# A change to a kernel

A Trainium2 kernel in raw Bass. Each change is traced through the code before it is run; then its result is given, and at the end why.

## The inputs

From the reference program:

~~~python
D_MODEL = 1024
BATCH = 1
SEQ = 512
DEPTH = 2
GRID_W = 64
CTX_LEN = 256
MIX_WIDTH = D_MODEL
F_GROUPS = 4
F_CH = MIX_WIDTH // 2 // F_GROUPS
F_WIDTH = F_GROUPS * F_CH
H_DIFF = 4
DH = MIX_WIDTH // 2 // H_DIFF // 2
DV = 2 * DH
QK_WIDTH = H_DIFF * 2 * DH
ATT_WIDTH = H_DIFF * DV
F0 = 0
Q0 = F0 + F_WIDTH
K0 = Q0 + QK_WIDTH
V0 = K0 + QK_WIDTH
G0 = V0 + ATT_WIDTH
EVEN_IN = G0 + MIX_WIDTH
CONV_WIDTH = MIX_WIDTH
CONV_K = 3
ODD_IN = 4 * CONV_WIDTH
N_EVEN = (DEPTH + 1) // 2
N_ODD = DEPTH // 2
ROPE_BASE = 10000.0
Q_BLOCK = 128
EPS = 1e-6
ATTN_SCALE = DH ** -0.5
HEAD_DIM = 64
A_HEADS = 8
A_KV = 2
B_HEADS = 8
B_KV = 2
C_HEADS = 16
D_FF = 2816
WINDOW = 128
NA_KH = 8
NA_KW = 16
ROPE_THETA = 10000.0
EVEN_IN_2 = (A_HEADS + 2 * A_KV + B_HEADS + 2 * B_KV) * HEAD_DIM
EVEN_OUT = (A_HEADS + B_HEADS) * HEAD_DIM
ODD_IN_2 = 3 * C_HEADS * HEAD_DIM
ODD_OUT = C_HEADS * HEAD_DIM
NEG_INF = -1e30
_drawn_inputs = setup_inputs
def setup_inputs(seed=0):
    out = dict(first_inputs(seed))
    for name, value in second_inputs(seed + 1).items():
        if name != "x":
            out[name + "_2"] = value
    return out
def setup_inputs(seed=0):
    import zlib
    import numpy as np
    out = dict(_drawn_inputs(seed))
    spreads = {}
    factors = {'even_q_norm': 8.0,
     'even_k_norm': 8.0,
     'even_lambda_q1': 8.0,
     'even_subln': 6.927,
     'mix_norm_2': 2.692,
     'a_q_norm_2': 8.0,
     'a_k_norm_2': 8.0,
     'b_sink_2': 64.0,
     'c_rel_bias_2': 7.107}
    for name, (base, spread) in spreads.items():
        noise = np.random.default_rng([zlib.crc32(name.encode()), seed]).standard_normal(out[name].shape)
        drawn = base * np.exp(spread * noise) if base else spread * noise
        out[name] = __import__('jax').numpy.asarray(drawn.astype(out[name].dtype))
    for name, factor in factors.items():
        out[name] = (out[name] * factor).astype(out[name].dtype)
    return out
~~~

## The kernel

This version passes the check below. Parts that the changes do not touch are left out, as marked.

~~~python
import math
from contextlib import ExitStack
import concourse.bass as bass
from concourse import mybir
import numpy as np
P = 128
F32 = mybir.dt.float32
F32R = mybir.dt.float32r
ALU = mybir.AluOpType
ACT = mybir.ActivationFunctionType
AX = mybir.AxisListType
D = 1024
TOK = 512
CTX = 256
KEYS = TOK + CTX
DH = 64
# ... lines 17 to 19 left out
NA_KW = 16
# ... lines 21 to 42 left out
VEC = {}
# ... lines 44 to 47 left out
    VEC[_name] = _c
    _c += _n
NVEC = _c
SCALE = DH ** -0.5
CALLS = []
# ... lines 53 to 65 left out
def chunks_of(j):
    return [k for k in (j - 1, j, j + 1) if 0 <= k < 4]
BAND = [(j, k) for j in range(4) for k in chunks_of(j)]
def build(nc, wstream, vecs, lams, xt, ctxt, cmat, rope, dft, wmask, nmask, nbias, out):
    with ExitStack() as ctx:
# ... lines 71 to 77 left out
        ar = sb("ar", [P, 30720], F32R)
        x = sb("x", [P, KT, TOK])
        vec = sb("vec", [P, NVEC])
        mat = sb("mat", [P, 5, P])
        rt = sb("rt", [P, 4, TOK])
        tb = sb("tb", [P, 8, TOK])
        nb = sb("nb", [P, 5, TOK])
        par = sb("par", [P, 120])
        tiny = sb("tiny", [P, 64])
        still = sb("still", [P, 4])
        c_win = sb("c_win", [P, KT, 15])
        pb = ctx.enter_context(nc.psum_tensor("pb", [P, 8, 512], F32))
        ident, ones, bones, rot_axial, rot_1d = (mat[:, i, :] for i in range(5))
        sq = [nb[:, 0, :], nb[:, 1, :]]
        acc, sd, rstd = nb[:, 2, :], nb[:, 3, :], nb[:, 4, :]
        def area(off, a, b):
            return ar[:, off:off + a * b].rearrange("p (a b) -> p a b", a=a)
        def vcol(name, i=0):
            return vec[:, VEC[name] + i:VEC[name] + i + 1]
        HA = [area(0, KT, KEYS), area(KT * KEYS, KT, KEYS)]
        DFTN = [[area(14336 + 4096 * m + 2048 * s, 4, TOK) for s in range(2)] for m in range(2)]
        FAB = [[area(22528 + 2048 * b + 1024 * s, 4, 256) for s in range(2)] for b in range(2)]
        FU = [[area(26624 + 1024 * b + 512 * s, 1, TOK)[:, 0, :] for s in range(2)] for b in range(2)]
        DFTC = [area(28672 + 256 * s, 1, 256)[:, 0, :] for s in range(2)]
        KA = [area(14336 + 3072 * s, 4, KEYS) for s in range(2)]
        QA = [area(20480 + 2048 * s, 4, TOK) for s in range(2)]
        VA = [area(24576 + 3072 * s, 6, TOK) for s in range(2)]
        PTA = [area(3072 * s, 6, TOK) for s in range(2)]
        YA = [area(6144 + 4096 * s, KT, TOK) for s in range(2)]
        H = [area(4096 * s, KT, TOK) for s in range(2)]
        A_FFN = [area(8192 + JT * TOK * s, JT, TOK) for s in range(2)]
# ... lines 109 to 115 stand in the diff
        O_QK = [[[area(17408 + 2048 * b + 1024 * w + 512 * s, 1, TOK)[:, 0, :] for s in range(2)]
                 for w in range(2)] for b in range(2)]
        O_PT = [[ar[:, 21504 + 13 * P * (2 * b + s):21504 + 13 * P * (2 * b + s + 1)] for s in range(2)]
                for b in range(2)]
        O_P = [tb[:, :, :].rearrange("p a b -> p (a b)")[:, 3 * P * i:3 * P * (i + 1)] for i in range(6)]
        def pt_tiles(u, part):
            h, j = divmod(u, 4)
            k0, n = chunks_of(j)[0], len(chunks_of(j))
            first = j if j < 2 else j - 2
# ... lines 125 to 134 stand in the diff
        s_hi = sem("w_hi_split")
        s_still = sem("still_zero")
        s_split = sem("w_split")
        s_group = sem("groups_multiplied")
        s_ada = sem("ada_groups_multiplied")
        s_ev = sem("banks_evacuated")
        s_ld = {n: sem("loaded_" + n) for n in ("vec", "mat", "x", "ctx", "rope", "dft", "dftc", "x2", "wmask", "lams",
                                                 "nmask")}
# ... lines 143 to 154 left out
        s_vhi, s_vlo, s_vt = sem("v_hi"), sem("v_lo"), sem("v_turned")
# ... lines 156 to 159 left out
        s_zero = sem("band_corners_zeroed")
        s_lam = sem("lambda_exp")
        at = {n: sem("attn_" + n) for n in ("s", "mx", "e", "p", "t", "hi", "lo", "o", "ob", "osq", "oss", "oln", "ors",
                                            "y", "yhi", "ylo")}
        bt = {n: sem("attn2_" + n) for n in ("s", "mx", "e", "es", "r", "p", "t", "hi", "lo", "o", "yhi", "ylo")}
        ct = {n: sem("attn3_" + n) for n in ("s", "mx", "e", "p", "t", "hi", "lo", "o", "yhi", "ylo", "qk_hi", "bm")}
        ht = {n: sem("conv_" + n) for n in ("s", "yhi", "ylo")}
        ft = {n: sem("ffn_" + n) for n in ("s", "a", "ahi", "alo")}
        NORMS = ["n0", "n0c", "n1", "n2", "n3", "n4", "n5", "n6", "n7", "n8"]
        ns = {n: sem(f"norm_{n}") for n in ("sq", "acc", "ss", "ln", "rs", "t", "hi", "lo")}
# ... lines 170 to 177 left out
        FFN_X = {"ffn0": "n2", "ffn1": "n4", "ffn2": "n5", "ffn3": "n7"}
        FFN_NEXT = {"ffn0": "n3", "ffn1": "n5", "ffn2": "n6", "ffn3": "n8"}
        FFN_NUM = {"ffn0": 0, "ffn1": 1, "ffn2": 2, "ffn3": 3}
# ... lines 181 to 197 left out
        def _(sp):
            def free(seg, back, t=0):
# ... lines 200 to 202 left out
                else:
                    sp.wait_ge(s_split, t * RAW + (SPL0[seg] + back + 1))
# ... lines 205 to 219 left out
        def _(pool):
            pool.memset(still[:, :], 0.0).then_inc(s_still, 1)
            pool.wait_ge(s_still, 1)
            def split(g, n, t=0, guard=True):
                j = n % RAW
                pool.wait_ge(s_raw[j], t * 16 + 16 * (g // RAW + 1))
                if guard:
                    pool.wait_ge(s_group, t * RAW + (n - SPLIT + 1))
                pool.tensor_tensor(still[:, 0:1], still[:, 1:2], still[:, 2:3], ALU.add)
                pool.tensor_scalar(w_hi[:, n % SPLIT, :], raw[:, j, :], 1.0, 1.0, ALU.mult, ALU.mult)\
                    .then_inc(s_hi, 1)
                pool.wait_ge(s_hi, t * RAW + (n + 1))
                pool.tensor_tensor(w_lo[:, n % SPLIT, :], raw[:, j, :], w_hi[:, n % SPLIT, :].bitcast(F32),
                                   ALU.subtract).then_inc(s_split, 1)
            masks = rt[:, 0:3, :].rearrange("p a b -> p (a b)")
            biases = rt[:, 2:4, :].rearrange("p a b -> p (a b)")
            def bias_mask(u):
                h, j = divmod(u, 4)
                cs = chunks_of(j)
                n, first, at_mask = P * len(cs), (cs[0] - j + 1) * P, BAND.index((j, cs[0])) * P
                if j == 0:
                    pool.wait_ge(s_nb[h % 2], 16 * (h // 2 + 1))
                if u >= 6:
                    pool.wait_ge(ct["t"], u - 5)
                b0 = 256 + 384 * (h % 2) + first
                pool.tensor_tensor(O_P[u % 6][:, 0:n], biases[:, b0:b0 + n], masks[:, at_mask:at_mask + n],
                                   ALU.add).then_inc(ct["bm"], 1)
            for seg, groups in SEGMENTS:
# ... lines 248 to 268 stand in the diff
                if seg == "odd2_qk":
                    pool.wait_ge(s_ld["nmask"], 16)
                    pool.wait_ge(ns["lo"], norm0("n6", "lo") + KT)
                    for b in range(2):
                        for part in range(2):
                            pool.tensor_scalar(O_PT[b][part][:, 6 * P:7 * P], ident, 0.0, 0.0, ALU.mult, ALU.mult)\
                                .then_inc(s_zero, 1)
                    for i in range(3):
                        split(g0 + i, n0 + i)
# ... lines 278 to 290 left out
        def _(pe):
# ... lines 292 to 395 left out
            def qk_extra(c):
# ... lines 397 to 401 left out
                if roped:
                    seg, m = CALLS[c][:2]
# ... lines 404 to 449 left out
            def scores_a(u, m):
# ... lines 451 to 454 left out
                rows = slice(64 * m, 64 * m + 64)
# ... lines 456 to 506 left out
            two_groups(TILE0["even_out"], SPL0["even_out"], lambda b, k: YA[b][:, k, :],
                       lambda k: pe.wait_ge(at["ylo"], k + 1))
# ... lines 509 to 520 left out
            for m in range(8):
                bank_free(TILE0["odd_out"] + m)
                group(m % 4, SPL0["odd_out"] + m, lambda b, k: YO[b][:, k, :],
                      (lambda k: pe.wait_ge(ht["ylo"], k + 1)) if m == 0 else None)
            def ffn(name):
                n0, t0, norm, i = SPL0[name], TILE0[name], FFN_X[name], FFN_NUM[name]
# ... lines 527 to 544 left out
            for m in range(12):
                tile_no = TILE0["even2"] + m
# ... lines 547 to 549 left out
                        qk_extra(12 + m - 1)
                    if m >= 9:
                        qk_extra(18 + m - 9)
                group(m % 4, SPL0["even2"] + m, lambda b, k: H[b][:, k, :], h_ready("n3") if m == 0 else None,
                      middle=extras)
                if m in (7, 8):
                    pe.wait_ge(s_ev, tile_no)
                    for t in range(4):
# ... lines 558 to 621 stand in the diff
                pe.wait_ge(s_ev, TILE0["odd2_v"])
                for i in range(4):
                    n = SPL0["odd2_v"] + 4 * half + i
                    arrived(n)
                    for kk in range(2):
                        k = 2 * i + kk
                        if half == 0:
                            pe.wait_ge(ns["lo"], norm0("n6", "lo") + k + 1)
                        for t in range(4):
                            for q, (a, b) in enumerate(PASSES):
                                mm = pe.matmul(pb[:, 4 * half + t, :], H[a][:, k, t * P:(t + 1) * P],
# ... lines 633 to 635 left out
            def scores_c(u):
                h, j = divmod(u, 4)
                if u >= 3:
                    pe.wait_ge(ct["mx"], u - 2)
                pe.wait_ge(s_ev, TILE0["odd2_qk"] + 2 * (h // 2) + 2)
                rows = slice(64 * (h % 2), 64 * (h % 2) + 64)
                lo, hi = chunks_of(j)[0], chunks_of(j)[-1] + 1
                qq, kk = O_QK[(h // 2) % 2]
                for i, (a, b) in enumerate(PASSES):
                    mm = pe.matmul(pb[:, C_BANKS[u % 3], 0:(hi - lo) * P], qq[a][rows, j * P:(j + 1) * P],
                                   kk[b][rows, lo * P:hi * P], start=(i == 0), stop=(i == 2))
                mm.then_inc(ct["s"], 1)
            def turn_c(u):
                pe.wait_ge(ct["p"], u + 1)
                if u >= 2:
                    pe.wait_ge(ct["lo"], u - 1)
                for c in range(len(chunks_of(u % 4))):
# ... lines 653 to 658 stand in the diff
                    pe.wait_ge(ct["lo"], 4 * h + 4)
                    if h >= 1:
# ... lines 661 to 667 stand in the diff
                                   start=(c == 0 and i == 0), stop=(c == 3 and i == 2))
                if c == 3:
                    mm.then_inc(ct["o"], 1)
            def qk_piece(n):
                m, piece = divmod(n, 4)
                if piece == 0:
                    pe.wait_ge(s_ev, TILE0["odd2_qk"] + (m - 1 if m > 1 else -4))
                    arrived(SPL0["odd2_qk"] + m)
                for k in (2 * piece, 2 * piece + 1):
                    for i, (a, b) in enumerate(PASSES):
# ... lines 678 to 693 left out
            for m in range(8):
                bank_free(TILE0["odd2_out"] + m)
                group(m % 4, SPL0["odd2_out"] + m, lambda b, k: O_VY[b][:, k, :],
                      (lambda k: pe.wait_ge(ct["ylo"], 2 * k + 2)) if m == 0 else None)
            ffn("ffn3")
        @block.scalar
        def _(act):
            act.dma_start(vec[:, :], vecs).then_inc(s_ld["vec"], 16)
# ... lines 702 to 708 left out
            def norm_rstd(norm, bank=7, n=TOK, dst=rstd):
# ... lines 710 to 715 left out
                act.activation(dst[:, 0:n], sd[:, 0:n], ACT.Exp, scale=-0.5).then_inc(ns["rs"], 1)
            def norm_hi(norm, k, dst, t_in, shift=None):
                act.wait_ge(ns["t"], norm0(norm, "t") + k + 1)
                if shift is None:
                    act.activation(dst, t_in, ACT.Copy).then_inc(ns["hi"], 1)
# ... lines 721 to 812 left out
            for u in range(19):
# ... lines 814 to 816 left out
                if u < 16:
                    for m in range(2):
# ... lines 819 to 821 left out
                        act.activation(pbuf(u)[:, m * KEYS:(m + 1) * KEYS],
                                       pb[:, 4 + 2 * m:6 + 2 * m, :].rearrange("p a b -> p (a b)")[:, 0:KEYS],
                                       ACT.Exp, bias=tiny[:, 16 + 2 * (u % 2) + m:17 + 2 * (u % 2) + m],
                                       accum_out=tiny[:, 20 + 2 * (u % 2) + m:21 + 2 * (u % 2) + m])\
# ... lines 826 to 849 left out
            def next_norm(norm, m, evacuated):
                act.wait_ge(s_ev, evacuated)
                if norm in LATER:
# ... lines 853 to 855 left out
                    act.activation(tile(H[0], m), xtile(m), ACT.Copy, scale=scale).then_inc(ns["hi"], 1)
# ... lines 857 to 861 left out
            def hi_tiles(norm, shift=None, permute=False):
                for k in range(KT):
                    act.wait_ge(ns["t"], norm0(norm, "t") + k + 1)
                    dst, src = H[0][:, k, :], tb[:, k % 2, :]
                    if permute:
                        dst, src = col_order(dst), by_column(src)
                    if shift is None:
                        act.activation(dst, src, ACT.Copy).then_inc(ns["hi"], 1)
                    else:
                        act.activation(dst, src, ACT.Identity, bias=par[:, shift + k:shift + k + 1])\
                            .then_inc(ns["hi"], 1)
            tail("n1", TILE0["even_out"])
            hi_tiles("n1", 56)
            with act.Fori(0, 8) as t:
# ... lines 876 to 878 left out
                act.activation(tile(YO[0], t), tb[:, 6, :], ACT.Copy).then_inc(ht["yhi"], 1)
# ... lines 880 to 894 left out
            dest = {0: E_Q[0][0][:, 0, :], 1: E_Q[0][0][:, 1, :], 2: E_Q[0][0][:, 2, :], 3: E_Q[0][0][:, 3, :],
                    4: E_K[0][0], 5: E_K[1][0], 8: E_Q[1][0][:, 0, :], 9: E_Q[1][0][:, 1, :],
                    10: E_Q[1][0][:, 2, :], 11: E_Q[1][0][:, 3, :]}
            c = 12
            for m in range(12):
                if m not in (6, 7):
                    act.wait_ge(s_group, SPL0["even2"] + m + 1)
                    if CALLS[c][2] is not None:
                        qk_square(c, m % 4)
                    qk_rest(c, dest[m])
# ... lines 905 to 946 stand in the diff
            ffn("ffn1")
            ffn("ffn2")
            hi_tiles("n6", permute=True)
            for half in range(2):
                for t in range(4):
                    act.wait_ge(s_group, SPL0["odd2_v"] + 4 * half + 4)
                    act.activation(O_VY[0][:, 4 * half + 1:4 * half + 5, t * P:(t + 1) * P],
                                   pb[:, 4 * half + t, :].rearrange("p (a b) -> p a b", a=4), ACT.Copy)\
                        .then_inc(s_vhi, 1)
# ... lines 956 to 970 left out
            for u in range(64 + 7):
                if u % 4 == 3 and (u + 5) // 4 < 16:
                    qk_hi((u + 5) // 4)
                if 3 <= u < 67:
# ... lines 975 to 978 left out
                    if v in (0, 4):
                        act.wait_ge(s_zero, 4 + 2 * (v // 4) + 2)
                    cs = len(chunks_of(v % 4))
                    act.activation(pt_tiles(v, 0), pb[:, CT_BANKS[v % 2], 0:cs * P]
                                   .rearrange("p (a b) -> p a b", a=cs), ACT.Copy).then_inc(ct["hi"], 1)
                if u < 64:
                    h, j = divmod(u, 4)
                    p = O_P[u % 6][:, 0:P * len(chunks_of(j))]
                    act.wait_ge(ct["mx"], u + 1)
                    act.activation(p, p, ACT.Exp, bias=tiny[:, 8 + u % 4:9 + u % 4],
                                   accum_out=tiny[:, 12 + u % 4:13 + u % 4]).then_inc(ct["e"], 1)
                    if j == 3 and h + 2 < 16:
                        load_bias(h + 2)
                if u >= 7 and (u - 7) % 4 == 3:
                    h = (u - 7) // 4
                    rows = slice(64 * (h % 2), 64 * (h % 2) + 64)
                    act.wait_ge(ct["o"], h + 1)
                    act.activation(O_VY[0][rows, h // 2, :], pb[rows, 7, :], ACT.Copy).then_inc(ct["yhi"], 1)
# ... lines 997 to 1003 left out
        def _(dve):
            chain = [0]
            def link(ins):
                chain[0] += 1
                ins.then_inc(s_dve, 1)
                dve.wait_ge(s_dve, chain[0])
# ... lines 1010 to 1031 left out
            for which in range(2):
# ... lines 1033 to 1036 left out
                ins = dve.scalar_tensor_tensor(par[:, 16 + 8 * which:24 + 8 * which],
# ... lines 1038 to 1049 left out
                    dve.tensor_tensor(dst_lo, t_buf, dst_hi, ALU.subtract).then_inc(ns["lo"], 1)
# ... lines 1051 to 1078 left out
            for m in range(6):
# ... lines 1080 to 1085 left out
                if 1 <= m < 5:
                    g = m - 1
                    for half in range(2):
                        dve.wait_ge(s_fab_hi, 2 * g + half + 1)
                        dst = [FAB[g % 2][s][:, 2 * half:2 * half + 2, :].rearrange("p a b -> p (a b)")
# ... lines 1091 to 1157 left out
            for u in range(19):
# ... lines 1159 to 1164 left out
                if 1 <= u <= 16:
                    v = u - 1
                    for half in range(2):
                        cols = slice((v % 4) * P, (v % 4) * P + P)
# ... lines 1169 to 1221 left out
            def norm_tiles(norm, scale, shift=None, permute=False):
                dve.wait_ge(ns["rs"], norm0(norm, "rs") + 1)
                for k in range(KT + 1):
                    if k < KT:
                        norm_now(norm, k, x[:, k, :], rstd, scale(k), tb[:, k % 2, :])
                    if k >= 1:
                        q = k - 1
                        lo, hi, t_in = H[1][:, q, :], H[0][:, q, :].bitcast(F32), tb[:, q % 2, :]
                        if permute:
                            lo, hi, t_in = col_order(lo), col_order(hi), by_column(t_in)
# ... lines 1232 to 1239 left out
            with dve.Fori(0, 8) as t:
# ... lines 1241 to 1245 left out
                n0, t0 = SPL0["odd_in"], TILE0["odd_in"]
                dve.wait_ge(s_group, t * 4 + (n0 + 1))
                dve.tensor_copy(tb[:, 0, :], pb[:, 0, :]).then_inc(s_ev, 1)
                dve.wait_ge(s_group, t * 4 + (n0 + 2))
                dve.wait_ge(s_ev, t * 4 + (t0 + 1))
                dve.tensor_tensor(padded[:, 1:TOK + 1], tb[:, 0, :], pb[:, 1, :], ALU.mult).then_inc(s_ev, 1)
# ... lines 1252 to 1257 left out
                dve.wait_ge(s_group, t * 4 + (n0 + 3))
                dve.tensor_tensor(tb[:, 2, :], tb[:, 1, :], pb[:, 2, :], ALU.mult).then_inc(s_ev, 1)
                dve.wait_ge(ht["s"], t + 1)
                dve.wait_ge(s_ev, t * 4 + (t0 + 3))
                dve.tensor_tensor(tb[:, 6, :], tb[:, 2, :], tb[:, 3, :], ALU.mult).then_inc(s_ev, 1)
                dve.wait_ge(ht["yhi"], t + 1)
                dve.tensor_tensor(tile(YO[1], t), tb[:, 6, :], tile(YO[0], t).bitcast(F32), ALU.subtract)\
                    .then_inc(ht["ylo"], 1)
            chain[0] += 8 * LINKS
            tail("n2", "odd_out", 1, SPL0["odd_out"], TILE0["odd_out"], lambda m: par[:, 72 + m:73 + m])
            def ffn(name):
                n0, t0, i = SPL0[name], TILE0[name], FFN_NUM[name]
                dve.wait_ge(ns["rs"], norm0(FFN_X[name], "rs") + 1)
                with dve.Fori(0, JT // 2) as t:
                    for j in range(2):
                        dve.wait_ge(s_group, t * 4 + (n0 + 2 * j + 1))
                        dve.tensor_tensor(tb[:, j, :], pb[:, 2 * j, :], rstd, ALU.mult).then_inc(s_ev, 1)
                        dve.wait_ge(s_group, t * 4 + (n0 + 2 * j + 2))
                        dve.tensor_tensor(tb[:, 4 + j, :], pb[:, 2 * j + 1, :], rstd, ALU.mult).then_inc(s_ev, 1)
# ... lines 1277 to 1287 left out
            dest = {m: [E_Q[0][s][:, m, :] for s in range(2)] for m in range(4)}
            dest.update({4: E_K[0], 5: E_K[1]})
            dest.update({8 + m: [E_Q[1][s][:, m, :] for s in range(2)] for m in range(4)})
            c = 12
            for m in range(12):
                dve.wait_ge(s_group, SPL0["even2"] + m + 1)
                if m in (6, 7):
                    dve.tensor_copy(tb[:, m, :], pb[:, m % 4, :]).then_inc(s_ev, 1)
                else:
                    qk_gain(c, m % 4)
# ... lines 1298 to 1360 stand in the diff
            def qk_lo(m):
                i, w = divmod(m, 2)
                dve.wait_ge(ct["qk_hi"], m + 1)
                dve.scalar_tensor_tensor(O_QK[i % 2][w][1], pb[:, m % 2, :], SCALE if w == 0 else 1.0,
                                         O_QK[i % 2][w][0].bitcast(F32), ALU.mult, ALU.subtract)\
                    .then_inc(s_ev, 1)
            qk_lo(0)
            qk_lo(1)
            for u in range(64 + 7):
                if u % 4 == 3 and (u + 5) // 4 < 16:
                    qk_lo((u + 5) // 4)
                if u < 64:
                    h, j = divmod(u, 4)
                    n = P * len(chunks_of(j))
                    p, mx = O_P[u % 6][:, 0:n], tiny[:, 8 + u % 4:9 + u % 4]
# ... lines 1376 to 1379 left out
                    dve.tensor_scalar(mx, tiny[:, 40 + u % 2:41 + u % 2], -1.0, None, ALU.mult)\
                        .then_inc(ct["mx"], 1)
                if 1 <= u < 65:
# ... lines 1383 to 1387 left out
                    dve.tensor_scalar(p, p, r, None, ALU.mult).then_inc(ct["p"], 1)
                if 3 <= u < 67:
                    v = u - 3
                    cs = len(chunks_of(v % 4))
                    dve.wait_ge(ct["hi"], v + 1)
                    dve.tensor_tensor(pt_tiles(v, 1), pb[:, CT_BANKS[v % 2], 0:cs * P]
                                      .rearrange("p (a b) -> p a b", a=cs), pt_tiles(v, 0).bitcast(F32),
                                      ALU.subtract).then_inc(ct["lo"], 1)
                if u >= 7 and (u - 7) % 4 == 3:
                    h = (u - 7) // 4
                    rows = slice(64 * (h % 2), 64 * (h % 2) + 64)
                    dve.wait_ge(ct["yhi"], h + 1)
                    dve.tensor_tensor(O_VY[1][rows, h // 2, :], pb[rows, 7, :], O_VY[0][rows, h // 2, :].bitcast(F32),
                                      ALU.subtract).then_inc(ct["ylo"], 1)
# ... lines 1402 to 1407 left out
def constants():
    f = np.float32
    ident, ones = np.eye(P, dtype=f), np.ones((P, P), f)
    head = np.kron(np.eye(2, dtype=f), np.ones((DH, DH), f))
# ... lines 1412 to 1421 left out
    half = DH // 2
# ... lines 1423 to 1444 left out
def kernel(**inputs):
# ... lines 1446 to 1487 left out
    def cols(v):
# ... lines 1489 to 1491 left out
    def rows(v):
# ... lines 1493 to 1504 left out
    for cc in range(NA_KW):
        for r in range(ROWS):
            first = 32 + (NA_KW - 1) - NA_KW - cc
# ... lines 1508 to 1522 left out
~~~

## The check

Each version is built for the chip and then run in the instruction-level simulator with its race detector on. The run must end, and the outputs must be finite and agree with the reference within bounds. A version can fail by a data race, a semaphore race, a deadlock, NaN or inf, wrong values, a read of memory that it has not written, or a refusal by the build. The simulator fills memory that was never written with NaN and refuses most reads of bytes that still belong to an earlier tile. The race detector takes semaphore waits and drains, with what follows from them, as order. Queue order serves between TensorE's matmuls and transposes, except in the row-tile case below; on another engine it does not order a compute instruction's write after an earlier compute instruction's read, whatever the distance. It also counts as data races, when nothing orders them, two engines on one PSUM bank and 32-partition quadrant, reads included; two matmuls from different row tiles of one tiling mode into one bank and quadrant; and two Pool instructions in which different Q7 cores both read or both write the same 16 partitions, the cores being counted from each operand's start partition. A wait on an engine's compute instruction covers its earlier compute instructions. Most reads of SBUF or PSUM bytes last written under another tensor's name are refused, padding included.

## Change 1, to the kernel above

~~~diff
--- before.py
+++ after.py
@@ -109,7 +109,8 @@
         YO = [area(8192 + 4096 * s, KT, TOK) for s in range(2)]
         E_Q = [[area(8192 + 6144 * g + 2048 * s, 4, TOK) for s in range(2)] for g in range(2)]
         E_K = [[area(8192 + 6144 * g + 4096 + 512 * s, 1, TOK)[:, 0, :] for s in range(2)] for g in range(2)]
-        E_V = [[area(8192 + 6144 * g + 5120 + 512 * s, 4, P) for s in range(2)] for g in range(2)]
+        E_VP = [[ar[:, o:o + 8 * P].rearrange("p (s k c) -> p s k c", s=2, k=4)
+                 for o in (8192 + 6144 * g + 5120, 20480 + 1024 * g)] for g in range(2)]
         E_PT = [[area(4096 * b + 2048 * s, 4, TOK) for s in range(2)] for b in range(2)]
         Y2 = [area(22528 + 4096 * s, KT, TOK) for s in range(2)]
         O_VY = [area(8192 + 4608 * s, 9, TOK) for s in range(2)]
@@ -125,10 +126,11 @@
             whole = O_PT[h % 2][part][:, first * P:(first + 12) * P].rearrange("p (k c) -> p k c", k=4)
             return whole[:, k0:k0 + n, (j - first) * P:(j - first + 1) * P]
         C_WIN = tb[:, 3, 0:KT * 14].rearrange("p (k c) -> p k c", k=KT)
-        S_BANKS = (4, 5, 0)
+        S_BANKS = ((0, 1), (4, 5))
+        T_BANKS = (3, 6, 7)
         C_BANKS = (4, 5, 3)
         CT_BANKS = (6, 2)
-        P_ROWS = (0, 1, 2, 4)
+        P_ROWS = ((0, 1), (2, 4), (5, 6))
         PASSES = ((0, 0), (0, 1), (1, 0))
         W = (w_hi, w_lo)
         s_raw = [sem(f"raw_loaded{i}") for i in range(RAW)]
@@ -248,21 +250,23 @@
                 if seg.startswith("ada"):
                     continue
                 g0, n0 = RAW0[seg], SPL0[seg]
+                if seg == "even2":
+                    for i in range(groups):
+                        split(g0 + i, n0 + i)
+                        if 2 <= i < 6:
+                            half = E_VP[(i - 2) // 2][i % 2]
+                            pool.memset(half.rearrange("p s k c -> p (s k c)").bitcast(F32), 0.0).then_inc(s_zero, 1)
+                    continue
                 if seg == "even2_out":
                     split(g0, n0)
                     split(g0 + 1, n0 + 1)
-                    for u in range(64):
-                        if u in (34, 38):
-                            b = (u - 34) // 4
-                            pool.wait_ge(bt["o"], 7 + b)
-                            for part in range(2):
-                                pool.tensor_scalar(E_PT[b][part][:, 1, 3 * P:4 * P], ident, 0.0, 0.0, ALU.mult,
-                                                   ALU.mult).then_inc(s_zero, 1)
-                        n = TOK if u < 32 else P * len(chunks_of(u % 4))
-                        p = tb[:, P_ROWS[u % 4], 0:n]
-                        pool.wait_ge(bt["r"], u + 1)
-                        pool.tensor_scalar(p, p, tiny[:, 44 + u % 4:45 + u % 4], 1.0, ALU.mult, ALU.mult)\
-                            .then_inc(bt["p"], 1)
+                    for w in range(32):
+                        n = TOK if w < 16 else P * len(chunks_of(w % 4))
+                        pool.wait_ge(bt["r"], w + 1)
+                        for side in range(2):
+                            p = tb[:, P_ROWS[w % 3][side], 0:n]
+                            pool.tensor_scalar(p, p, tiny[:, 40 + 2 * (w % 4) + side:41 + 2 * (w % 4) + side], 1.0,
+                                               ALU.mult, ALU.mult).then_inc(bt["p"], 1)
                     for i in range(2, groups):
                         split(g0 + i, n0 + i)
                     continue
@@ -558,64 +562,67 @@
                         mm = pe.transpose(pb[:, m - 3, t * P:(t + 1) * P], tb[:, m - 1, t * P:(t + 1) * P], ident)
                     mm.then_inc(s_vt, 1)
             qk_extra(21)
-            def unit_b(u):
-                return u // 32, (u % 32) // 8, (u % 8) // 4, u % 4
-            def scores_b(u):
-                g, i, s, j = unit_b(u)
-                if u >= 3:
-                    pe.wait_ge(bt["e"], u - 2)
-                rows = slice(64 * s, 64 * s + 64)
+            def pair_b(w):
+                return w // 16, (w % 16) // 4, w % 4
+            def scores_b(w):
+                g, i, j = pair_b(w)
+                if w >= 2:
+                    pe.wait_ge(bt["e"], 2 * (w - 2) + 2)
                 lo, hi = (0, 4) if g == 0 else (chunks_of(j)[0], chunks_of(j)[-1] + 1)
                 for q, (a, b) in enumerate(PASSES):
-                    mm = pe.matmul(pb[:, S_BANKS[u % 3], 0:(hi - lo) * P], E_Q[g][a][rows, i, j * P:(j + 1) * P],
-                                   E_K[g][b][rows, lo * P:hi * P], start=(q == 0), stop=(q == 2))
-                mm.then_inc(bt["s"], 1)
-            def turn_b(u):
-                g, i, s, j = unit_b(u)
-                pe.wait_ge(bt["p"], u + 1)
-                if u >= 2:
-                    pe.wait_ge(bt["lo"], u - 1)
-                n = 4 if g == 0 else len(chunks_of(j))
-                for c in range(n):
-                    mm = pe.transpose(pb[:, 6 + u % 2, c * P:(c + 1) * P], tb[:, P_ROWS[u % 4], c * P:(c + 1) * P],
-                                      ident)
-                mm.then_inc(bt["t"], 1)
-            GLOBAL = [(k, 0, 4) for k in range(4)]
-            BANDED = [(1, 0, 4), (0, 0, 2), (2, 1, 4), (3, 2, 4)]
-            def values_b(n):
-                head, c = divmod(n, 4)
-                g = head // 8
-                if c == 0:
-                    pe.wait_ge(bt["lo"], 4 * head + 4)
-                    if head >= 2:
-                        pe.wait_ge(bt["ylo"], head - 1)
-                    if g == 1:
-                        pe.wait_ge(s_zero, 2 * (head % 2) + 2)
-                k, q0, q1 = (BANDED if g else GLOBAL)[c]
-                for q, (a, b) in enumerate(PASSES):
-                    mm = pe.matmul(pb[:, 2 + head % 2, q0 * P:q1 * P], E_V[g][a][:, k, :],
-                                   E_PT[head % 2][b][:, k, q0 * P:q1 * P],
-                                   start=(c == 0 and q == 0), stop=(c == 3 and q == 2))
-                if c == 3:
+                    for side in range(2):
+                        rows = slice(64 * side, 64 * side + 64)
+                        mm = pe.matmul(pb[:, S_BANKS[w % 2][side], 0:(hi - lo) * P],
+                                       E_Q[g][a][rows, i, j * P:(j + 1) * P], E_K[g][b][rows, lo * P:hi * P],
+                                       start=(q == 0), stop=(q == 2))
+                        if q == 2:
+                            mm.then_inc(bt["s"], 1)
+            def turn_b(w):
+                g, i, j = pair_b(w)
+                for side in range(2):
+                    n = 2 * w + side
+                    pe.wait_ge(bt["p"], n + 1)
+                    if n >= 3:
+                        pe.wait_ge(bt["lo"], n - 2)
+                    for c in range(4 if g == 0 else len(chunks_of(j))):
+                        mm = pe.transpose(pb[:, T_BANKS[n % 3], c * P:(c + 1) * P],
+                                          tb[:, P_ROWS[w % 3][side], c * P:(c + 1) * P], ident)
+                    mm.then_inc(bt["t"], 1)
+            GLOBAL = [[(k, 2 * half, 2 * half + 2) for k in range(4)] for half in range(2)]
+            BANDED = [[(1, 0, 2), (0, 0, 2), (2, 1, 2)], [(2, 2, 4), (3, 2, 4), (1, 2, 3)]]
+            def values_b(half, side):
+                head = half // 2
+                g = head // 4
+                pe.wait_ge(bt["lo"], 4 * half + 2 + side + 1)
+                if side == 0 and half % 2 == 0 and head >= 1:
+                    pe.wait_ge(bt["ylo"], head)
+                pieces = (BANDED if g else GLOBAL)[half % 2]
+                for c, (k, q0, q1) in enumerate(pieces):
+                    for q, (a, b) in enumerate(PASSES):
+                        mm = pe.matmul(pb[:, 2, q0 * P:q1 * P], E_VP[g][a][:, side, k, :],
+                                       E_PT[side][b][:, k, q0 * P:q1 * P],
+                                       start=(side == 0 and c == 0 and q == 0),
+                                       stop=(side == 1 and c == len(pieces) - 1 and q == 2))
+                if side == 1:
                     mm.then_inc(bt["o"], 1)
             pe.wait_ge(s_ev, TILE0["even2"] + 12)
-            pe.wait_ge(s_vlo, 4)
+            pe.wait_ge(s_vlo, 6)
             pe.wait_ge(s_qlo, 17)
-            for u in range(64 + 8):
-                if u == 3:
+            for w in range(32 + 4):
+                if w == 1:
                     pe.wait_ge(s_qlo, 22)
-                if u < 64:
-                    scores_b(u)
-                if u >= 8:
-                    values_b(u - 8)
-                if 3 <= u < 67:
-                    turn_b(u - 3)
+                if w < 32:
+                    scores_b(w)
+                if 2 <= w < 34:
+                    turn_b(w - 2)
+                if w >= 4:
+                    values_b((w - 4) // 2, w % 2)
             for m in range(8):
                 bank_free(TILE0["even2_out"] + m)
                 if m == 2:
-                    pe.wait_ge(bt["ylo"], 16)
+                    pe.wait_ge(bt["ylo"], 8)
                 group(m % 4, SPL0["even2_out"] + m, lambda b, k: Y2[b][:, k, :],
-                      (lambda k: pe.wait_ge(bt["ylo"], 2 * k + 2)) if m == 0 else None)
+                      (lambda k: pe.wait_ge(bt["ylo"], k + 1)) if m == 0 else None)
             ffn("ffn1")
             ffn("ffn2")
             for half in range(2):
@@ -653,6 +660,7 @@
                     mm = pe.transpose(pb[:, CT_BANKS[u % 2], c * P:(c + 1) * P], O_P[u % 6][:, c * P:(c + 1) * P],
                                       ident)
                 mm.then_inc(ct["t"], 1)
+            WHOLE = [(1, 0, 4), (0, 0, 2), (2, 1, 4), (3, 2, 4)]
             def values_c(n):
                 h, c = divmod(n, 4)
                 if c == 0:
@@ -661,7 +669,7 @@
                         pe.wait_ge(ct["ylo"], h)
                     if h < 2:
                         pe.wait_ge(s_zero, 4 + 2 * h + 2)
-                k, q0, q1 = BANDED[c]
+                k, q0, q1 = WHOLE[c]
                 for i, (a, b) in enumerate(PASSES):
                     mm = pe.matmul(pb[:, 7, q0 * P:q1 * P], O_VY[a][:, h // 2 + 1, k * P:(k + 1) * P],
                                    O_PT[h % 2][b][:, (3 * k + q0) * P:(3 * k + q1) * P],
@@ -905,42 +913,47 @@
                     c += 1
                 if m in (8, 9):
                     act.wait_ge(s_vt, m - 7)
-                    act.activation(E_V[m - 8][0].rearrange("p a b -> p (a b)"), pb[:, m - 4, :], ACT.Copy)\
-                        .then_inc(s_vhi, 1)
+                    act.wait_ge(s_zero, 2 * (m - 7))
+                    for side in range(2):
+                        cols = slice(64 * side, 64 * side + 64)
+                        act.activation(E_VP[m - 8][0][:, side, :, cols],
+                                       pb[:, m - 4, :].rearrange("p (k c) -> p k c", k=4)[:, :, cols], ACT.Copy)\
+                            .then_inc(s_vhi, 1)
             act.wait_ge(s_qlo, 22)
             act.dma_start(tb[:, 3, 0:3 * P], wmask).then_inc(s_ld["wmask"], 16)
-            for u in range(64 + 8):
-                if 3 <= u < 67:
-                    v = u - 3
-                    head, j = v // 4, v % 4
-                    c0, cs = (0, 4) if v < 32 else (chunks_of(j)[0], len(chunks_of(j)))
-                    act.wait_ge(bt["t"], v + 1)
-                    if j == 0 and head >= 2:
-                        act.wait_ge(bt["o"], head - 1)
-                    act.activation(E_PT[head % 2][0][:, c0:c0 + cs, j * P:(j + 1) * P],
-                                   pb[:, 6 + v % 2, 0:cs * P].rearrange("p (a b) -> p a b", a=cs),
-                                   ACT.Copy).then_inc(bt["hi"], 1)
-                if u < 64:
-                    g, j = u // 32, u % 4
+            for w in range(32 + 5):
+                if w >= 8 and w % 4 == 0:
+                    head = (w - 8) // 4
+                    act.wait_ge(bt["o"], 2 * head + 2)
+                    act.activation(Y2[0][:, head, :], pb[:, 2, :], ACT.Copy).then_inc(bt["yhi"], 1)
+                if 2 <= w < 34:
+                    v = w - 2
+                    j = v % 4
+                    c0, cs = (0, 4) if v < 16 else (chunks_of(j)[0], len(chunks_of(j)))
+                    if v % 2 == 0 and v >= 4:
+                        act.wait_ge(bt["o"], v // 2 - 1)
+                    for side in range(2):
+                        n = 2 * v + side
+                        act.wait_ge(bt["t"], n + 1)
+                        act.activation(E_PT[side][0][:, c0:c0 + cs, j * P:(j + 1) * P],
+                                       pb[:, T_BANKS[n % 3], 0:cs * P].rearrange("p (a b) -> p a b", a=cs),
+                                       ACT.Copy).then_inc(bt["hi"], 1)
+                if w < 32:
+                    g, j = w // 16, w % 4
                     n = TOK if g == 0 else P * len(chunks_of(j))
-                    p = tb[:, P_ROWS[u % 4], 0:n]
-                    act.wait_ge(bt["mx"], u + 1)
-                    if u >= 4:
-                        act.wait_ge(bt["t"], u - 3)
-                    act.activation(p, pb[:, S_BANKS[u % 3], 0:n] if g == 0 else p, ACT.Exp,
-                                   bias=tiny[:, 8 + u % 4:9 + u % 4],
-                                   accum_out=tiny[:, 12 + u % 4:13 + u % 4]).then_inc(bt["e"], 1)
+                    act.wait_ge(bt["mx"], w + 1)
+                    if w >= 3:
+                        act.wait_ge(bt["t"], 2 * (w - 3) + 2)
+                    for side in range(2):
+                        p, col = tb[:, P_ROWS[w % 3][side], 0:n], 2 * (w % 4) + side
+                        act.activation(p, pb[:, S_BANKS[w % 2][side], 0:n] if g == 0 else p, ACT.Exp,
+                                       bias=tiny[:, 8 + col:9 + col], accum_out=tiny[:, 16 + col:17 + col])\
+                            .then_inc(bt["e"], 1)
                     if g == 1:
-                        h = 4 * ((u // 4) % 2) + (u % 32) // 8
-                        act.activation(tiny[:, 24 + u % 4:25 + u % 4], tiny[:, 8 + u % 4:9 + u % 4], ACT.Exp,
-                                       bias=vcol("sink", h)).then_inc(bt["es"], 1)
-                if u >= 8 and (u - 8) % 4 == 3:
-                    head = (u - 8) // 4
-                    g, i, s = head // 8, (head % 8) // 2, head % 2
-                    rows = slice(64 * s, 64 * s + 64)
-                    act.wait_ge(bt["o"], head + 1)
-                    act.activation(Y2[0][rows, 4 * g + i, :], pb[rows, 2 + head % 2, :], ACT.Copy)\
-                        .then_inc(bt["yhi"], 1)
+                        for side in range(2):
+                            h, col = 4 * side + (w % 16) // 4, 2 * (w % 4) + side
+                            act.activation(tiny[:, 24 + col:25 + col], tiny[:, 8 + col:9 + col], ACT.Exp,
+                                           bias=vcol("sink", h)).then_inc(bt["es"], 1)
             tail("n4", TILE0["even2_out"])
             act.dma_start(rt[:, 0:3, :].rearrange("p a b -> p (a b)")[:, 0:1280], nmask)\
                 .then_inc(s_ld["nmask"], 16)
@@ -1298,63 +1311,71 @@
                     qk_done(c, TILE0["even2"] + m + 1, *dest[m])
                     c += 1
                 if m in (8, 9):
-                    dve.wait_ge(s_vhi, 6 + m - 7)
-                    dve.tensor_tensor(E_V[m - 8][1].rearrange("p a b -> p (a b)"), pb[:, m - 4, :],
-                                      E_V[m - 8][0].rearrange("p a b -> p (a b)").bitcast(F32), ALU.subtract)\
-                        .then_inc(s_vlo, 1)
+                    for side in range(2):
+                        cols = slice(64 * side, 64 * side + 64)
+                        dve.wait_ge(s_vhi, 6 + 2 * (m - 8) + side + 1)
+                        dve.tensor_tensor(E_VP[m - 8][1][:, side, :, cols],
+                                          pb[:, m - 4, :].rearrange("p (k c) -> p k c", k=4)[:, :, cols],
+                                          E_VP[m - 8][0][:, side, :, cols].bitcast(F32), ALU.subtract)\
+                            .then_inc(s_vlo, 1)
             wm = tb[:, 3, 0:3 * P]
-            for u in range(64 + 8):
-                if u < 64:
-                    g, j = u // 32, u % 4
-                    mx = tiny[:, 8 + u % 4:9 + u % 4]
-                    dve.wait_ge(bt["s"], u + 1)
+            minus_sink = tiny[:, 48:56].rearrange("p (s i) -> p s i", s=2)
+            link(dve.tensor_scalar(tiny[:, 48:56], vec[:, VEC["sink"]:VEC["sink"] + 8], -1.0, None, ALU.mult))
+            for w in range(32 + 5):
+                if 1 <= w < 33:
+                    v = w - 1
+                    c = 2 * (v % 4)
+                    dve.wait_ge(bt["e"], 2 * v + 2)
+                    total = tiny[:, 16 + c:18 + c]
+                    if v >= 16:
+                        dve.wait_ge(bt["es"], 2 * (v - 16) + 2)
+                        b = 36 + 2 * (v % 2)
+                        link(dve.tensor_tensor(tiny[:, b:b + 2], total, tiny[:, 24 + c:26 + c], ALU.add))
+                        total = tiny[:, b:b + 2]
+                    dve.reciprocal(tiny[:, 40 + c:42 + c], total).then_inc(bt["r"], 1)
+                if w < 32:
+                    g, i, j, c = w // 16, (w % 16) // 4, w % 4, 2 * (w % 4)
+                    dve.wait_ge(bt["s"], 2 * w + 2)
+                    s0, s1 = S_BANKS[w % 2]
                     if g == 0:
-                        dve.tensor_reduce(mx, pb[:, S_BANKS[u % 3], :], AX.X, ALU.max, negate=True)\
+                        dve.tensor_reduce(tiny[:, 8 + c:10 + c], pb[:, s0:s1 + 1, :], AX.X, ALU.max, negate=True)\
                             .then_inc(bt["mx"], 1)
                     else:
                         cs = chunks_of(j)
                         n, first = P * len(cs), (cs[0] - j + 1) * P
-                        if u == 32:
+                        if w == 16:
                             dve.wait_ge(s_ld["wmask"], 16)
-                        dve.wait_ge(bt["t"], u - 3)
-                        link(dve.tensor_tensor_reduce(tb[:, P_ROWS[u % 4], 0:n], pb[:, S_BANKS[u % 3], 0:n],
-                                                      wm[:, first:first + n], 1.0, -3.0e38, ALU.add, ALU.max,
-                                                      tiny[:, 40 + u % 2:41 + u % 2]))
-                        h = 4 * ((u // 4) % 2) + (u % 32) // 8
-                        dve.tensor_scalar(mx, tiny[:, 40 + u % 2:41 + u % 2], vcol("sink", h), -1.0, ALU.max,
-                                          ALU.mult).then_inc(bt["mx"], 1)
-                if 1 <= u < 65:
-                    v = u - 1
-                    dve.wait_ge(bt["e"], v + 1)
-                    total = tiny[:, 12 + v % 4:13 + v % 4]
-                    if v >= 32:
-                        dve.wait_ge(bt["es"], v - 31)
-                        link(dve.tensor_tensor(tiny[:, 42 + v % 2:43 + v % 2], total, tiny[:, 24 + v % 4:25 + v % 4], ALU.add))
-                        total = tiny[:, 42 + v % 2:43 + v % 2]
-                    dve.reciprocal(tiny[:, 44 + v % 4:45 + v % 4], total).then_inc(bt["r"], 1)
-                if 3 <= u < 67:
-                    v = u - 3
-                    head, j = v // 4, v % 4
-                    c0, cs = (0, 4) if v < 32 else (chunks_of(j)[0], len(chunks_of(j)))
-                    dst = [E_PT[head % 2][s][:, c0:c0 + cs, j * P:(j + 1) * P] for s in range(2)]
-                    dve.wait_ge(bt["hi"], v + 1)
-                    dve.tensor_tensor(dst[1], pb[:, 6 + v % 2, 0:cs * P].rearrange("p (a b) -> p a b", a=cs),
-                                      dst[0].bitcast(F32), ALU.subtract).then_inc(bt["lo"], 1)
-                if u >= 8 and (u - 8) % 4 == 3:
-                    head = (u - 8) // 4
-                    g, i, s = head // 8, (head % 8) // 2, head % 2
-                    rows = slice(64 * s, 64 * s + 64)
+                        dve.wait_ge(bt["t"], 2 * (w - 3) + 2)
+                        b = 32 + 2 * (w % 2)
+                        for side in range(2):
+                            link(dve.tensor_tensor_reduce(tb[:, P_ROWS[w % 3][side], 0:n],
+                                                          pb[:, S_BANKS[w % 2][side], 0:n], wm[:, first:first + n],
+                                                          1.0, -3.0e38, ALU.add, ALU.max,
+                                                          tiny[:, b + side:b + side + 1]))
+                        dve.scalar_tensor_tensor(tiny[:, 8 + c:10 + c], tiny[:, b:b + 2], -1.0, minus_sink[:, :, i],
+                                                 ALU.mult, ALU.min).then_inc(bt["mx"], 1)
+                if w >= 8 and w % 4 == 0:
+                    head = (w - 8) // 4
                     dve.wait_ge(bt["yhi"], head + 1)
-                    dve.tensor_tensor(Y2[1][rows, 4 * g + i, :], pb[rows, 2 + head % 2, :],
-                                      Y2[0][rows, 4 * g + i, :].bitcast(F32), ALU.subtract)\
-                        .then_inc(bt["ylo"], 1)
+                    dve.tensor_tensor(Y2[1][:, head, :], pb[:, 2, :], Y2[0][:, head, :].bitcast(F32),
+                                      ALU.subtract).then_inc(bt["ylo"], 1)
+                if 2 <= w < 34:
+                    v = w - 2
+                    j = v % 4
+                    c0, cs = (0, 4) if v < 16 else (chunks_of(j)[0], len(chunks_of(j)))
+                    for side in range(2):
+                        n = 2 * v + side
+                        dst = [E_PT[side][part][:, c0:c0 + cs, j * P:(j + 1) * P] for part in range(2)]
+                        dve.wait_ge(bt["hi"], n + 1)
+                        dve.tensor_tensor(dst[1], pb[:, T_BANKS[n % 3], 0:cs * P].rearrange("p (a b) -> p a b", a=cs),
+                                          dst[0].bitcast(F32), ALU.subtract).then_inc(bt["lo"], 1)
             tail("n4", "even2_out", 1, SPL0["even2_out"], TILE0["even2_out"], lambda m: 1.0)
             ffn("ffn1")
             ffn("ffn2")
             norm_tiles("n6", lambda k: vcol("mix_g", 8 + k), permute=True)
             for half in range(2):
                 for t in range(4):
-                    dve.wait_ge(s_vhi, 8 + 4 * half + t + 1)
+                    dve.wait_ge(s_vhi, 10 + 4 * half + t + 1)
                     dst = [O_VY[s][:, 4 * half + 1:4 * half + 5, t * P:(t + 1) * P] for s in range(2)]
                     dve.tensor_tensor(dst[1], pb[:, 4 * half + t, :].rearrange("p (a b) -> p a b", a=4),
                                       dst[0].bitcast(F32), ALU.subtract).then_inc(s_ev, 1)
~~~

### Trace

**Step 1. The hunks in order.**
- Layout: E_V becomes E_VP[g][part], a [P, 2, 4, 128] view in `ar` with one zero-padded copy per side.
- Constants: S_BANKS are pairs (0,1) and (4,5), T_BANKS are 3, 6, 7, and P_ROWS are three pairs of tb rows.
- Pool: four memsets go into seg even2 on s_zero. The four E_PT zeroings disappear. Scaling runs over 32 pairs.
- PE: scores, turns and values go by pair, values gather in bank 2, and the ylo waits change. values_c takes WHOLE, the old BANDED.
- ACT: V is split per side, and the pair loop has 37 trips.
- DVE: the same, with new tiny columns 32–55. The odd2 s_vhi base goes from 8 to 10.

**Step 2. E_VP addresses.** E_VP[0] lies at 13312–14336 and 20480–21504. E_VP[1] lies at 19456–20480 and 21504–22528. E_K[0] ends at 13312, E_Q[1] spans 14336–18432, E_K[1] ends at 19456, and Y2 starts at 22528. Nothing overlaps. Each view is 2·4·128 = 1024 columns, so the flattened memset is contiguous.

**Step 3. Can a memset hit A_FFN while ffn0 still reads it?** A_FFN covers 8192–30720. The first memset follows `split(g0 + 2, n0 + 2)`, which waits s_group ≥ n0 + 3 − SPLIT. With SPLIT ≤ 3 that is at least n0, meaning every ffn0 group is multiplied. SPLIT's value is left out. The printed tensors take 176,640 bytes, about 36 KB short of the usable 208 KiB. If a slot is one 1024-column group and RAW is 4 (both read off the code, neither printed), raw takes 16 KiB and SPLIT = 2 fills another 16 KiB, so 4 would not fit. The order holds on that reading.

**Step 4. Does the memset reach the later writers and the matmul?** ACT waits `s_zero, 2 * (m - 7)`: 2 at m=8 (both parts of group 0), 4 at m=9. DVE waits s_vhi, which follows ACT's wait, and PE waits bt["lo"], which follows DVE. Pool can provide these: split i=5 needs even2 group n0+6−SPLIT, multiplied well before m=9 on ACT. The memset writes through `.bitcast(F32)` bytes that matmuls read as F32R. Zero is exact in either, and the Trainium skill does not say that the producer's dtype matters. This remains a builder risk.

**Step 5. Semaphore bases.** s_zero ends even2 at 4, as the old E_PT zeroings did, so `4 + 2 * h + 2` still holds. s_vhi gains 4 instead of 2, so 6 → 10 matches the odd2 wait. s_vlo now gains 4, and the old wait of 4 with two increments implies a base of at least 2, so 6 is reachable.

**Step 6. Scores and row tiles.** w=0 writes banks 0 and 1, w=1 banks 4 and 5. Side 0 (rows 0–63) always takes the first, side 1 the second, so no bank mixes row tiles. Can bt["s"] ≥ 2w+2 be met with side 1 of w unfinished, by side 0 of w+1? The tensor engine page states that matmuls complete in program order, so w's two increments come first. Reuse waits `bt["e"], 2 * (w - 2) + 2`; for w=16 that is 30, pair 14 finished. Bank 1's even2 tile (m=9) is covered by s_ev + 12. qk_extra's banks are in left-out lines.

**Step 7. Turn banks.** n=0,1,2,3 use 3,6,7,3. n=3 waits lo ≥ 1, unit 0 done. For w=8, turn_b(6) has n=12,13 and waits lo ≥ 10, 11. Unit 10 is pair 5 side 0, which DVE finishes in trip 7. ACT's hi and DVE's lo on one bank are chained by bt["hi"], so no two engines meet in a bank.

**Step 8. values_b and accumulation.** w=4 is (half 0, side 0) and w=35 is (15, 1). Side 0 needs lo ≥ 4·half+3, units 4half and 4half+2; side 1 needs 4·half+4. Half 1's start clears the bank's bits while half 0's sums sit there. The PSUM page says bits are cleared, not data, and half 0 is not added to again. Side 1 begins without start and adds onto side 0; its padded V gives zero in rows 0–63. BANDED: half 0 uses k=1,0 for j=0,1 and k=2 for j=1; half 1 uses k=2,3 for j=2,3 and k=1 for j=2. That is exactly the band, every piece written, so the removed zero corners are not needed.

**Step 9. E_PT reuse.** Each side has one buffer; v=4 overwrites columns j=0 read by half 0. ACT waits `bt["o"], v // 2 - 1` = 1. v=6 waits 2; v=30 waits 14 and overwrites half 13's columns. DVE's write follows hi, so it inherits this.

**Step 10. Circular wait around w=8?** PE: scores 8 needs e 14 (ACT trip 6); turn 6 needs p 14, from r 7 in DVE trip 7; values(2,0) needs ylo 1. ACT trip 8 starts with o ≥ 2, given by PE trip 7, then yhi. DVE trip 8 does recip 7, mx 8 after scores 8, then ylo 1. Each source comes earlier, so no cycle. The last trip, 36, does head 7 with o ≥ 16, from PE trip 35.

**Step 11. tb rows.** w=0,1,2 take rows (0,1), (2,4), (5,6); row 3 holds the mask. Row 6 held V, whose transposes ACT has waited on through s_vt. Reuse waits bt["t"] ≥ 2(w−3)+2 on ACT, and on DVE for g=1.

**Step 12. tiny.** mx 8–15, sums 16–23, es 24–31, maxima 32–35, totals 36–39, reciprocals 40–47, minus sinks 48–55, within 64. DVE overwrites mx only after e(w−1), past ACT's read of w−4. Reciprocal v=4 follows hi of pair 2, hence Pool's scaling of pair 0. Columns 32–39 are rewritten two trips on, with an intervening `link` wait covering the earlier read. Could 48–55 hold something still live? Those lines are left out.

**Step 13. Values.** min(−max, −sink) equals −max(max, sink). minus_sink[:, :, i] picks heads i and 4+i, matching `h = 4 * side + ...`. The max reduction over [P, 2, 512] gives [P, 2]. Memset and Pool scaling touch only SBUF, and each VectorE instruction has at most one PSUM tensor.

**Step 14. The exit.** Y2[:, k] is head k = 4g+i, so ylo ≥ k+1 is right. m=2 waits ylo 8 before bank 2. The final ylo follows every lo on DVE, so bank 3 is also free.

**Step 15. Weighing.** No printed line produces a fault. The riskiest new access is the memset over A_FFN's bytes, closed by split's `pool.wait_ge(s_group, ...)` if SPLIT is as the space implies. Next come the F32 memset feeding F32R matmuls and the unseen use of tiny 48–55. The forecast is a pass.

Verdict before the run: it passes the check (chance of passing: 77 in 100).

### Result

The version failed with a data race.

~~~text
PsumBankConflict: PSUM bank conflict (core 0): DVE READ(pb) and the earlier Activation READ(pb) both use PSUM bank 4, partitions 0-31, and nothing orders them: the earlier instruction is Activation instruction #349 and engine DVE is only synchronized with Activation instructions through #348.
Prior Instruction I-10446 : ACT Activation out=[dt.float32r@ar_set+13888:[[30720, 128], [128, 4], [1, 64]]] in=[dt.float32@pb_set+2112:[[4096, 128], [128, 4], [1, 64]], 0, 1, 0] func=ActivationFunctionType.Copy  update:S[v_hi]++1
Current Instruction I-12618 : DVE TensorTensor wait:S[v_hi]>=7 out=[dt.float32r@ar_set+20480:[[30720, 128], [128, 4], [1, 64]]] in=[dt.float32@pb_set+2048:[[4096, 128], [128, 4], [1, 64]], dt.float32@ar_set+13312:[[30720, 128], [128, 4], [1, 64]]] op=AluOpType.subtract  update:S[v_lo]++1
~~~

## Trying a fix

The message sets two reads of PSUM bank 4 against each other. The earlier one, Activation instruction #349, is the side 1 copy at m=8: its `pb` offset 2112 is 2048 + 64, its output 13888 is 13312 + 512 + 64. The current one is the DVE subtract for side 0, `pb` offset 2048, waiting for `v_hi` at 7, so it is synchronized only through #348, the side 0 copy. The change split one ACT copy per bank into two and let DVE wait for `6 + 2 * (m - 8) + side + 1`. Disjoint columns do not help: the rule is per bank and quadrant. m=9 has the same slip in bank 5, with 9 where 10 is needed. A repair can put both ACT reads of the bank before the first DVE read. Raising DVE's wait does that for both m, without touching ACT or any count.

~~~diff
--- before.py
+++ after.py
@@ -1314,5 +1314,5 @@
                     for side in range(2):
                         cols = slice(64 * side, 64 * side + 64)
-                        dve.wait_ge(s_vhi, 6 + 2 * (m - 8) + side + 1)
+                        dve.wait_ge(s_vhi, 6 + 2 * (m - 8) + 2)
                         dve.tensor_tensor(E_VP[m - 8][1][:, side, :, cols],
                                           pb[:, m - 4, :].rearrange("p (k c) -> p k c", k=4)[:, :, cols],
~~~

DVE now waits for 8 at m=8 and 10 at m=9, after both ACT copies of that bank. ACT needs nothing from these subtracts to issue its second copy, so no cycle arises, and no increment changes. In the pair loop each ACT and DVE read of a shared bank is already chained, by mx, e, hi or yhi, or by lo or ylo through PE. What remains is a fault hidden by this one: tiny 48–55, tb row 5 and the base of `s_vlo` rest on left-out lines. Chance of passing: 84 in 100.

The patched version passed the check.

The run confirms that the higher wait removes the conflict and that no second fault showed behind it; the patched version was not run on a chip. The patch cures the fault. It gives up only the overlap of DVE's side 0 subtract with ACT's side 1 copy, which was the fault itself, and side 1's wait keeps its value. Another place is ACT: one increment per bank, on its second copy, with the later counts lowered to match. That form was not run.

## Why change 1 failed

The rule that decides the case is in the check: two engines on one PSUM bank and 32-partition quadrant conflict, reads included, unless something orders them. Before the change ACT read each V bank in one copy, so DVE's `6 + m - 7` waited for the whole of ACT's use of it. A chip would be harmed if the accesses overlap: the PSUM page of the Trainium skill reports that a ScalarE read against a VectorE read raises `PSUM_COLLISION`, mostly with wrong data for the readers.

The trace in hindsight. Step 5 came closest. It counted four s_vhi increments and fixed the later base, "6 → 10", but never set DVE's own wait in the m loop beside the two ACT copies. Step 4 passed the handoff with "DVE waits s_vhi, which follows ACT's wait", which settles only the zeroing. The unchecked assumption was that a wait on side 0's copy frees the bank for DVE. Writing out the counts for m=8, with the bank that each side reads, would have shown otherwise.

Step 7 did ask about two engines in one bank, but its answer covers only T_BANKS, where each unit gets one ACT copy followed by one DVE subtract. Step 13's count of PSUM operands per VectorE instruction does not test conflicts between engines. Step 15's "No printed line produces a fault" is therefore false. The SPLIT and tiny doubts did not stop the patched version. Step 3's 176,640 bytes leaves out par, tiny, still and c_win (1,232 bytes) and vec, a miscount that only shrinks the space left and had no part in this failure.

To carry over. When one engine's read of a PSUM bank is split into several instructions, check that another engine's access to that bank and 32-partition quadrant is ordered before or after each of them, not only after the one that produces its operand. Where nothing orders the accesses, disjoint columns in the same bank and quadrant still conflict, even between two reads.
